# Layer-0 start-up: input projection from the raw, unnormalised input with gain-scaled weights, deferred RMS factor, and explicit instruction order on three engines

A Trainium2 kernel in Tile, reviewed for correctness before it was run.

## The reference

~~~python
import jax, jax.numpy as jnp
from jax import lax
import numpy as np
D_MODEL = 1024
BATCH = 1
SEQ = 256
DEPTH = 2
MLA_HEADS = 8
MLA_NOPE = 64
MLA_ROPE = 32
MLA_V = 64
MLA_Q_RANK = 256
MLA_KV_RANK = 128
Q_BLOCK = 128
CONV_CH = 512
CONV_WIDTH = 31
RET_HEADS = 4
RET_DK = 128
RET_DV = 256
RET_CHUNK = 128
FFN_HIDDEN = -(-8 * D_MODEL // (3 * 256)) * 256
N_BRANCH = 3
ROPE_BASE = 10000.0
EPS = 1e-6
IN_SPLITS = (MLA_Q_RANK, MLA_KV_RANK, MLA_ROPE, 2 * CONV_CH,
             RET_HEADS * RET_DK, RET_HEADS * RET_DK, RET_HEADS * RET_DV, RET_HEADS * RET_DV,
             N_BRANCH * D_MODEL)
IN_COLS = (MLA_Q_RANK + MLA_KV_RANK + MLA_ROPE + 2 * CONV_CH + 2 * RET_HEADS * RET_DK
           + 2 * RET_HEADS * RET_DV + N_BRANCH * D_MODEL)
kernel_name = "hybrid_mla_conformer_retention_encoder"
def rms_norm(x, g):
    xf = x.astype(jnp.float32)
    y = xf * lax.rsqrt(jnp.mean(xf * xf, -1, keepdims=True) + EPS)
    return (y * g.astype(jnp.float32)).astype(x.dtype)
def layer_norm(x, g, b):
    xf = x.astype(jnp.float32)
    mu = jnp.mean(xf, -1, keepdims=True)
    var = jnp.mean(jnp.square(xf - mu), -1, keepdims=True)
    y = (xf - mu) * lax.rsqrt(var + EPS)
    return (y * g.astype(jnp.float32) + b.astype(jnp.float32)).astype(x.dtype)
def rope_tables(positions, dim):
    inv = ROPE_BASE ** (-jnp.arange(0, dim, 2, dtype=jnp.float32) / dim)
    ang = positions.astype(jnp.float32)[..., None] * inv
    return jnp.cos(ang), jnp.sin(ang)
def apply_rope(x, cos, sin):
    if x.ndim == 4:
        cos, sin = cos[:, :, None, :], sin[:, :, None, :]
    cos, sin = cos.astype(x.dtype), sin.astype(x.dtype)
    x1, x2 = jnp.split(x, 2, axis=-1)
    return jnp.concatenate([x1 * cos - x2 * sin, x2 * cos + x1 * sin], axis=-1)
def mla_branch(c_q, c_kv, k_pe, cos, sin, q_norm, w_uq, kv_norm, w_ukv, w_o):
    B, S, _ = c_q.shape
    q = (rms_norm(c_q, q_norm) @ w_uq).reshape(B, S, MLA_HEADS, MLA_NOPE + MLA_ROPE)
    q_nope = q[..., :MLA_NOPE]
    q_pe = apply_rope(q[..., MLA_NOPE:], cos, sin)
    kv = (rms_norm(c_kv, kv_norm) @ w_ukv).reshape(B, S, MLA_HEADS, MLA_NOPE + MLA_V)
    k_nope, v = kv[..., :MLA_NOPE], kv[..., MLA_NOPE:]
    k_pe = apply_rope(k_pe, cos, sin)
    scale = (MLA_NOPE + MLA_ROPE) ** -0.5
    nq = S // Q_BLOCK
    qn_b = q_nope.reshape(B, nq, Q_BLOCK, MLA_HEADS, MLA_NOPE).swapaxes(0, 1)
    qp_b = q_pe.reshape(B, nq, Q_BLOCK, MLA_HEADS, MLA_ROPE).swapaxes(0, 1)
    def block(args):
        qn, qp = args
        s = (jnp.einsum('bqhd,bkhd->bhqk', qn, k_nope)
             + jnp.einsum('bqhr,bkr->bhqk', qp, k_pe))
        p = jax.nn.softmax(s.astype(jnp.float32) * scale, axis=-1).astype(v.dtype)
        return jnp.einsum('bhqk,bkhd->bqhd', p, v)
    o = lax.map(block, (qn_b, qp_b))
    o = o.swapaxes(0, 1).reshape(B, S, MLA_HEADS * MLA_V)
    return o @ w_o
def conv_branch(u, w_dw, b_dw, ln_g, ln_b, w_pw):
    a, gate = jnp.split(u, 2, axis=-1)
    a = a * jax.nn.sigmoid(gate)
    y = lax.conv_general_dilated(
        a, w_dw[:, None, :].astype(a.dtype), window_strides=(1,),
        padding=[(CONV_WIDTH // 2, CONV_WIDTH // 2)],
        dimension_numbers=('NWC', 'WIO', 'NWC'), feature_group_count=CONV_CH) + b_dw
    y = jax.nn.silu(layer_norm(y, ln_g, ln_b))
    return y @ w_pw
def retention_direction(q, k, v, log_gamma, strict):
    C = q.shape[3]
    idx = jnp.arange(C, dtype=jnp.float32)
    diff = idx[:, None] - idx[None, :]
    mask = (diff > 0) if strict else (diff >= 0)
    lg = log_gamma[:, None, None]
    decay = jnp.where(mask, jnp.exp(jnp.where(mask, diff, 0.0) * lg), 0.0).astype(q.dtype)
    scores = jnp.einsum('bhnqd,bhnkd->bhnqk', q, k) * decay[None, :, None]
    inner = jnp.einsum('bhnqk,bhnke->bhnqe', scores, v)
    k_dec = k * jnp.exp((C - 1 - idx)[None, :] * log_gamma[:, None]).astype(k.dtype)[None, :, None, :, None]
    u = jnp.einsum('bhnkd,bhnke->nbhde', k_dec, v)
    chunk_decay = jnp.exp(C * log_gamma).astype(u.dtype)[None, :, None, None]
    def step(state, xs):
        q_c, u_c = xs
        out = jnp.einsum('bhqd,bhde->bhqe', q_c, state)
        return chunk_decay * state + u_c, out
    state0 = jnp.zeros(u.shape[1:], u.dtype)
    _, cross = lax.scan(step, state0, (jnp.moveaxis(q, 2, 0), u))
    cross = jnp.moveaxis(cross, 0, 2) * jnp.exp((idx + 1)[None, :] * log_gamma[:, None]).astype(q.dtype)[None, :, None, :, None]
    return inner + cross
def retention_branch(q, k, v, g, cos, sin, decay_logits, gn_g, w_o):
    B, S, _ = q.shape
    nc = S // RET_CHUNK
    q = apply_rope(q.reshape(B, S, RET_HEADS, RET_DK), cos, sin)
    k = apply_rope(k.reshape(B, S, RET_HEADS, RET_DK), cos, sin) * (RET_DK ** -0.5)
    v = v.reshape(B, S, RET_HEADS, RET_DV)
    def chunked(t):
        return t.reshape(B, nc, RET_CHUNK, RET_HEADS, -1).transpose(0, 3, 1, 2, 4)
    def unchunk(t):
        return t.transpose(0, 2, 3, 1, 4).reshape(B, S, RET_HEADS, -1)
    def flip(t):
        return jnp.flip(t, axis=1)
    log_gamma = jax.nn.log_sigmoid(decay_logits.astype(jnp.float32))
    fwd = retention_direction(chunked(q), chunked(k), chunked(v), log_gamma[0], False)
    bwd = retention_direction(chunked(flip(q)), chunked(flip(k)), chunked(flip(v)), log_gamma[1], True)
    o = unchunk(fwd) + flip(unchunk(bwd))
    of = o.astype(jnp.float32)
    mu = jnp.mean(of, -1, keepdims=True)
    var = jnp.mean(jnp.square(of - mu), -1, keepdims=True)
    on = ((of - mu) * lax.rsqrt(var + EPS)).reshape(B, S, RET_HEADS * RET_DV)
    on = (on * gn_g.astype(jnp.float32)).astype(g.dtype)
    return (jax.nn.silu(g) * on) @ w_o
def setup_inputs(seed: int = 0) -> dict:
    key = jax.random.key(seed)
    ks = jax.random.split(key, 32)
    f32 = jnp.float32
    def w(k, shape, fan_in):
        return jax.random.normal(k, shape, f32) * (fan_in ** -0.5)
    def gain(k, shape):
        return 1.0 + 0.02 * jax.random.normal(k, shape, f32)
    def bias(k, shape):
        return 0.02 * jax.random.normal(k, shape, f32)
    L = DEPTH
    x = jax.random.normal(ks[0], (BATCH, SEQ, D_MODEL), f32)
    offset = jax.random.randint(ks[1], (BATCH, 1), 0, SEQ, dtype=jnp.int32)
    positions = offset + jnp.arange(SEQ, dtype=jnp.int32)[None, :]
    k_exp = 5.0 + jnp.arange(RET_HEADS, dtype=f32)
    base_logit = jnp.log(jnp.exp2(k_exp) - 1.0)
    ret_decay_logits = base_logit[None, None, :] + 0.1 * jax.random.normal(ks[2], (L, 2, RET_HEADS), f32)
    return {
        "x": x,
        "positions": positions,
        "ln_mix_pre": gain(ks[3], (L, D_MODEL)),
        "ln_mix_post": gain(ks[4], (L, D_MODEL)),
        "ln_ffn_pre": gain(ks[5], (L, D_MODEL)),
        "ln_ffn_post": gain(ks[6], (L, D_MODEL)),
        "w_in": w(ks[7], (L, D_MODEL, IN_COLS), D_MODEL),
        "mla_q_norm": gain(ks[8], (L, MLA_Q_RANK)),
        "mla_w_uq": w(ks[9], (L, MLA_Q_RANK, MLA_HEADS * (MLA_NOPE + MLA_ROPE)), MLA_Q_RANK),
        "mla_kv_norm": gain(ks[10], (L, MLA_KV_RANK)),
        "mla_w_ukv": w(ks[11], (L, MLA_KV_RANK, MLA_HEADS * (MLA_NOPE + MLA_V)), MLA_KV_RANK),
        "mla_w_o": w(ks[12], (L, MLA_HEADS * MLA_V, D_MODEL), MLA_HEADS * MLA_V),
        "conv_w_dw": w(ks[13], (L, CONV_WIDTH, CONV_CH), CONV_WIDTH),
        "conv_b_dw": bias(ks[14], (L, CONV_CH)),
        "conv_ln_g": gain(ks[15], (L, CONV_CH)),
        "conv_ln_b": bias(ks[16], (L, CONV_CH)),
        "conv_w_pw": w(ks[17], (L, CONV_CH, D_MODEL), CONV_CH),
        "ret_decay_logits": ret_decay_logits,
        "ret_gn_g": gain(ks[18], (L, RET_HEADS * RET_DV)),
        "ret_w_o": w(ks[19], (L, RET_HEADS * RET_DV, D_MODEL), RET_HEADS * RET_DV),
        "w_out": w(ks[20], (L, D_MODEL, D_MODEL), D_MODEL),
        "ffn_w_gate": w(ks[21], (L, D_MODEL, FFN_HIDDEN), D_MODEL),
        "ffn_w_up": w(ks[22], (L, D_MODEL, FFN_HIDDEN), D_MODEL),
        "ffn_w_down": w(ks[23], (L, FFN_HIDDEN, D_MODEL), FFN_HIDDEN),
    }
def reference(x, positions, ln_mix_pre, ln_mix_post, ln_ffn_pre, ln_ffn_post, w_in,
              mla_q_norm, mla_w_uq, mla_kv_norm, mla_w_ukv, mla_w_o,
              conv_w_dw, conv_b_dw, conv_ln_g, conv_ln_b, conv_w_pw,
              ret_decay_logits, ret_gn_g, ret_w_o, w_out,
              ffn_w_gate, ffn_w_up, ffn_w_down):
    B, S, _ = x.shape
    points = np.cumsum(IN_SPLITS)[:-1].tolist()
    cos_m, sin_m = rope_tables(positions, MLA_ROPE)
    cos_r, sin_r = rope_tables(positions, RET_DK)
    for l in range(DEPTH):
        h = rms_norm(x, ln_mix_pre[l])
        proj = h @ w_in[l]
        c_q, c_kv, k_pe, conv_u, r_q, r_k, r_v, r_g, gate_logits = jnp.split(proj, points, axis=-1)
        y_mla = mla_branch(c_q, c_kv, k_pe, cos_m, sin_m, mla_q_norm[l], mla_w_uq[l],
                           mla_kv_norm[l], mla_w_ukv[l], mla_w_o[l])
        y_conv = conv_branch(conv_u, conv_w_dw[l], conv_b_dw[l], conv_ln_g[l], conv_ln_b[l], conv_w_pw[l])
        y_ret = retention_branch(r_q, r_k, r_v, r_g, cos_r, sin_r, ret_decay_logits[l],
                                 ret_gn_g[l], ret_w_o[l])
        gates = jax.nn.sigmoid(gate_logits).reshape(B, S, N_BRANCH, D_MODEL)
        merged = gates[:, :, 0] * y_mla + gates[:, :, 1] * y_conv + gates[:, :, 2] * y_ret
        x = x + rms_norm(merged @ w_out[l], ln_mix_post[l])
        h = rms_norm(x, ln_ffn_pre[l])
        f = (jax.nn.silu(h @ ffn_w_gate[l]) * (h @ ffn_w_up[l])) @ ffn_w_down[l]
        x = x + rms_norm(f, ln_ffn_post[l])
    return x
_drawn_inputs = setup_inputs
def setup_inputs(seed=0):
    import zlib
    import numpy as np
    out = dict(_drawn_inputs(seed))
    spreads = {}
    factors = {'ln_ffn_post': 3.134,
     'mla_q_norm': 8.0,
     'mla_kv_norm': 8.0,
     'conv_ln_g': 10.522,
     'conv_ln_b': 10.286,
     'ret_gn_g': 12.221}
    for name, (base, spread) in spreads.items():
        noise = np.random.default_rng([zlib.crc32(name.encode()), seed]).standard_normal(out[name].shape)
        drawn = base * np.exp(spread * noise) if base else spread * noise
        out[name] = __import__('jax').numpy.asarray(drawn.astype(out[name].dtype))
    for name, factor in factors.items():
        out[name] = (out[name] * factor).astype(out[name].dtype)
    return out
~~~

## The kernel before

This version passed the check below.

Parts that the change does not touch are left out, as marked.

~~~python
from contextlib import ExitStack
import concourse.bass as bass
import concourse.tile as tile
from concourse import mybir
from concourse.masks import make_identity
from concourse._compat import with_exitstack
F32 = mybir.dt.float32
F32R = mybir.dt.float32r
BF16 = mybir.dt.bfloat16
I32 = mybir.dt.int32
AF = mybir.ActivationFunctionType
ALU = mybir.AluOpType
AX = mybir.AxisListType
P = 128
D = 1024
SEQ = 256
NB = SEQ // P
DEPTH = 2
KT = D // P
LAG = 5
N_BRANCH = 3
NOPS = 0
TAPS = 2
NHI = 9
NLO = 8
NRAW = 5
WARM = 10
FFN = 2816
FT = FFN // P
EPS = 1e-6
MH, NOPE, ROPE, MV = 8, 64, 32, 64
QK = NOPE + ROPE
QR, KVR = 256, 128
RH, DK, DV = 4, 128, 256
CH, CW = 512, 31
PADW = SEQ + CW - 1
C_A = 0
C_CONV = QR + KVR + ROPE
C_RQ = C_CONV + 2 * CH
C_RK = C_RQ + RH * DK
C_RV = C_RK + RH * DK
C_RG = C_RV + RH * DV
C_GATE = C_RG + RH * DV
INV2PI = 0.15915494309189535
MAGIC = 12582912.0
PI = 3.1415925
TWO_PI_1 = 6.28125
TWO_PI_2 = 0.00193500518798828125
TWO_PI_3 = 3.0199159819567e-07
@with_exitstack
def tile_hybrid_encoder(
    ctx: ExitStack,
    tc: tile.TileContext,
    x: bass.AP,
    positions: bass.AP,
    ln_mix_pre: bass.AP,
    ln_mix_post: bass.AP,
    ln_ffn_pre: bass.AP,
    ln_ffn_post: bass.AP,
    w_in: bass.AP,
    mla_q_norm: bass.AP,
    mla_w_uq: bass.AP,
# ... lines 63 to 74 left out
    ffn_w_gate: bass.AP,
    ffn_w_up: bass.AP,
    ffn_w_down: bass.AP,
    inv_col: bass.AP,
    inv_row: bass.AP,
    rel: bass.AP,
    out: bass.AP,
):
    nc = tc.nc
    V, S, G, T = nc.vector, nc.scalar, nc.gpsimd, nc.tensor
    cst = ctx.enter_context(tc.tile_pool(name="cst", bufs=1))
    wp = ctx.enter_context(tc.tile_pool(name="wp", bufs=8))
    act = ctx.enter_context(tc.tile_pool(name="act", bufs=1))
    sm = ctx.enter_context(tc.tile_pool(name="sm", bufs=5))
    pacc = ctx.enter_context(tc.tile_pool(name="pacc", bufs=4, space=bass.MemoryType.PSUM))
    ptp = ctx.enter_context(tc.tile_pool(name="ptp", bufs=4, space=bass.MemoryType.PSUM))
    def big(name, dt=F32):
        return act.tile([P, 2048], dt, tag="big", name=name, bufs=6)
    def mid(name):
        return act.tile([P, 1024], F32, tag="mid", name=name, bufs=5)
    def half(name):
        return act.tile([P, 512], F32, tag="half", name=name, bufs=7)
    def acc():
        return pacc.tile([P, 512], F32, tag="acc", name="acc")
    def tp():
        return ptp.tile([P, 512], F32, tag="tp", name="tp")
    xs = cst.tile([P, NB, D], F32, tag="xs", name="xs")
    grow1 = mid("grow1")
    nc.sync.dma_start(grow1[0:1, :], ln_mix_pre[0:1, :])
    nc.sync.dma_start(xs[:, 0, :], x[0, 0:P, :])
    ones = cst.tile([1, P], F32, tag="ones", name="ones")
    V.memset(ones, 1.0)
    warm = act.tile([P, 512], BF16, tag="half", name="warm", bufs=7)
    G.memset(warm, 0.0)
    pw = tp()
    gfirst = [acc() for _ in range(2)]
    for i in range(WARM):
        T.matmul(pw, warm[:, :P], warm, start=True, stop=True)
        if i == 3:
            for c in range(2):
                T.matmul(gfirst[c], ones, grow1[0:1, c * 512:(c + 1) * 512], start=True, stop=True)
    ident = cst.tile([P, P], F32, tag="ident", name="ident")
    make_identity(nc, ident)
    nhalf = cst.tile([P, 8], F32, tag="nhalf", name="nhalf")
    G.memset(nhalf, -0.5)
    def rsqrt_eps(out_ap, var_ap):
        G.tensor_scalar(out_ap, var_ap, EPS, None, op0=ALU.add)
        G.tensor_tensor(out_ap, out_ap, nhalf[:, 0:out_ap.shape[-1]], op=ALU.pow)
    def rsqrt_sum(rs, ss):
        G.tensor_scalar(rs, ss[:, 1:2], ss[:, 0:1], EPS, op0=ALU.add, op1=ALU.add)
        G.tensor_tensor(rs, rs, nhalf[:, 0:1], op=ALU.pow)
    vec_steps = []
    pe_steps = []
    def nop():
        pass
    def drain(q, n=None):
        n = len(q) if n is None else min(n, len(q))
        for _ in range(n):
            q.pop(0)()
    def hi_tile():
        return wp.tile([P, 1024], F32R, tag="whi", name="whi", bufs=NHI)
    def lo_tile():
        return wp.tile([P, 1024], F32R, tag="wlo", name="wlo", bufs=NLO)
    def wraw(src, k, c):
        raw = wp.tile([P, 1024], F32, tag="raw", name="raw", bufs=NRAW)
        nc.sync.dma_start(raw[:, :k * c].rearrange("p (k c) -> p k c", k=k),
                          src.rearrange("(k p) c -> p k c", p=P))
        return raw
    def wunit(src, k, c):
        n = k * c
        raw = wraw(src, k, c)[:, :n]
        hi = hi_tile()[:, :n]
        S.copy(hi, raw)
        lo = lo_tile()[:, :n]
        V.tensor_sub(lo, raw, hi.bitcast(F32))
        drain(vec_steps, TAPS)
        return tuple(t.rearrange("p (k c) -> p k c", k=k) for t in (hi, lo))
    def split(hi, lo, src):
        S.copy(hi, src)
        V.tensor_sub(lo, src, hi.bitcast(F32))
    def mm3(o, lh, ll, rh, rl, start, stop):
        T.matmul(o, lh, rh, start=start, stop=False)
        T.matmul(o, lh, rl, start=False, stop=False)
        T.matmul(o, ll, rh, start=False, stop=stop)
    def tok_mm(o, a, b, k0, unit, k, first, last):
        ah, al = a
        wh, wl = unit
        for i in range(k):
            sl = slice(b * P, (b + 1) * P)
            mm3(o, ah[:, k0 + i, sl], al[:, k0 + i, sl], wh[:, i, :], wl[:, i, :],
                first and i == 0, last and i == k - 1)
    def tok_group(w, col, c, a, evac):
        units = [wunit(w[2 * i * P:(2 * i + 2) * P, col:col + c], 2, c) for i in range(4)]
        banks = [acc() for _ in range(NB)]
        for i in range(4):
            for b in range(NB):
                tok_mm(banks[b][:, :c], a, b, 2 * i, units[i], 2, i == 0, i == 3)
            if i == 3:
                for b in range(NB):
                    evac(b, banks[b])
            drain(pe_steps, 1)
    def feat_group(w, col, a, nk, evac):
        ah, al = a
        units = [wunit(w[k0 * P:(k0 + 4) * P, col:col + 256], 4, 256) for k0 in range(0, nk, 4)]
        ps = acc()
        pv = ps.rearrange("p (j n) -> p j n", j=2)
        for j in range(2):
            for k in range(nk):
                wh, wl = units[k // 4]
                js = slice(j * P, (j + 1) * P)
                mm3(pv[:, j, :], wh[:, k % 4, js], wl[:, k % 4, js], ah[:, k, :], al[:, k, :],
                    k == 0, k == nk - 1)
            if j == 1:
                evac(ps)
            if j == 1 or nk == KT:
                drain(pe_steps, 1)
    duals = []
    def dual_group(w, col, evac):
        units = [wunit(w[k0 * P:(k0 + 4) * P, col:col + 256], 4, 256) for k0 in range(0, KT, 4)]
        both = duals[-1]
        for j in range(2):
            js = slice(j * P, (j + 1) * P)
            ps = acc()
            for k in range(KT):
                wh, wl = (u[:, k % 4, js] for u in units[k // 4])
                if k == 0:
                    T.matmul(ps, wh, both[:, k, :], start=True, stop=False)
                T.matmul(ps[:, SEQ:], wl, both[:, k, :SEQ], start=False, stop=False)
                if k:
                    T.matmul(ps, wh, both[:, k, :], start=False, stop=k == KT - 1)
            evac(j, ps)
            drain(pe_steps, 1)
    def gain_tile(src):
        t = mid("gain")
        nc.sync.dma_start(t, src.partition_broadcast(P))
        return t
    def halves():
        return [slice(c * 512, (c + 1) * 512) for c in range(2)]
    def new_hT():
        t = act.tile([P, KT, 2 * SEQ], F32R, tag="hT", name="hT")
        duals.append(t)
        return t[:, :, :SEQ], t[:, :, SEQ:]
    def pre_norm(b, hn, ss, gain, hT):
        rs = sm.tile([P, 1], F32, tag="rs", name="rs")
        rsqrt_sum(rs, ss)
        for c, cs in enumerate(halves()):
            V.scalar_tensor_tensor(hn[:, cs], xs[:, b, cs], rs, gain[c], op0=ALU.mult, op1=ALU.mult)
        def transposes():
            for c in range(2):
                ps = tp()
                for j in range(4):
                    T.transpose(ps[:, j * P:(j + 1) * P], hn[:, (4 * c + j) * P:(4 * c + j + 1) * P], ident)
                pv = ps.rearrange("p (j n) -> p j n", j=4)
                split(hT[0][:, 4 * c:4 * c + 4, b * P:(b + 1) * P],
                      hT[1][:, 4 * c:4 * c + 4, b * P:(b + 1) * P], pv)
        return transposes
    def first_norm(b, gain, hT):
        hn = mid("hn")
        ss = sm.tile([P, 2], F32, tag="ss2", name="ss2")
        S.activation(hn[:, :512], xs[:, b, :512], AF.Square, scale=1.0 / 32.0, accum_out=ss[:, 0:1])
        V.scalar_tensor_tensor(hn[:, 512:], xs[:, b, 512:], 1.0 / D, xs[:, b, 512:],
                               op0=ALU.mult, op1=ALU.mult, accum_out=ss[:, 1:2])
        pre_norm(b, hn, ss, gain, hT)()
    def boundary(b, banks, gpost, gpre, hT):
        fg = mid("fg")
        ss = sm.tile([P, 2], F32, tag="ss2", name="ss2")
        rs = sm.tile([P, 1], F32, tag="rs", name="rs")
        for c, cs in enumerate(halves()):
            jk = half("junk")
            S.activation(jk, banks[c], AF.Square, scale=1.0 / 32.0, accum_out=ss[:, c:c + 1])
            V.tensor_tensor(fg[:, cs], banks[c], gpost[:, cs], op=ALU.mult)
        rsqrt_sum(rs, ss)
        if hT is not None:
            hn = mid("hn")
            s2 = sm.tile([P, 2], F32, tag="ss2", name="ss2")
        for c, cs in enumerate(halves()):
            V.scalar_tensor_tensor(xs[:, b, cs], fg[:, cs], rs, xs[:, b, cs], op0=ALU.mult, op1=ALU.add)
            if hT is not None:
                S.activation(hn[:, cs], xs[:, b, cs], AF.Square, scale=1.0 / 32.0, accum_out=s2[:, c:c + 1])
            else:
                nc.sync.dma_start(out[0, b * P:(b + 1) * P, cs], xs[:, b, cs])
        return None if hT is None else pre_norm(b, hn, s2, [gpre[:, cs] for cs in halves()], hT)
    HR = ROPE // 2
    NA = SEQ + NB * HR
    cosT = cst.tile([P, NA], F32, tag="cosT", name="cosT")
    sinT = cst.tile([P, NA], F32, tag="sinT", name="sinT")
    cosr = cosT[:, SEQ:].rearrange("p (b n) -> p b n", b=NB)
    sinr = sinT[:, SEQ:].rearrange("p (b n) -> p b n", b=NB)
    cosq = cst.tile([P, NB, HR], F32, tag="cosq", name="cosq")
    sinq = cst.tile([P, NB, HR], F32, tag="sinq", name="sinq")
    lg = cst.tile([P, DEPTH * 2 * RH], F32, tag="lg", name="lg")
    relt = cst.tile([P, 512], F32, tag="relt", name="relt")
    kpad = cst.tile([P, NB, QK], F32, tag="kpad", name="kpad")
    G.memset(kpad, 0.0)
    def setup_tables():
        pos_i = cst.tile([P, NB], I32, tag="posi", name="pos_i")
        nc.sync.dma_start(pos_i, positions.rearrange("o (b p) -> p (o b)", p=P),
                          allow_slow_non_contiguous=True)
        pos_r = act.tile([P, 512], I32, tag="half", name="pos_r", bufs=7)[:, :SEQ]
        nc.sync.dma_start(pos_r, positions[0].partition_broadcast(P))
        inv = half("inv")[:, :HR + 1]
        nc.sync.dma_start(inv[:, :1], inv_col)
        nc.sync.dma_start(inv[:, 1:], inv_row.partition_broadcast(P))
        lgt = half("lgt")
        n = DEPTH * 2 * RH
        xl = lgt[:, 0:n]
        nc.sync.dma_start(xl, ret_decay_logits.rearrange("l t h -> (l t h)").partition_broadcast(P))
        nc.sync.dma_start(relt, rel)
        pos = sm.tile([P, NB], F32, tag="pos", name="pos", bufs=1)
        V.tensor_copy(pos, pos_i)
        av = half("ang")[:, :NA]
        tv = half("tmp")[:, :NA]
        V.tensor_copy(av[:, :SEQ], pos_r)
        V.tensor_scalar(av[:, :SEQ], av[:, :SEQ], inv[:, 0:1], None, op0=ALU.mult)
        for b in range(NB):
            V.tensor_scalar(av[:, SEQ + b * HR:SEQ + (b + 1) * HR], inv[:, 1:], pos[:, b:b + 1], None, op0=ALU.mult)
        for dst, shift, off in ((sinT, 0.0, 0.0), (cosT, 0.25, 1.5707963267948966)):
            V.tensor_scalar(tv, av, INV2PI, shift, op0=ALU.mult, op1=ALU.add)
            V.tensor_scalar(tv, tv, MAGIC, None, op0=ALU.add)
            V.tensor_scalar(tv, tv, MAGIC, None, op0=ALU.subtract)
            V.scalar_tensor_tensor(dst, tv, -TWO_PI_1, av, op0=ALU.mult, op1=ALU.add)
            V.scalar_tensor_tensor(dst, tv, -TWO_PI_2, dst, op0=ALU.mult, op1=ALU.add)
            V.scalar_tensor_tensor(dst, tv, -TWO_PI_3, dst, op0=ALU.mult, op1=ALU.add)
            if off:
                V.tensor_scalar(dst, dst, off, None, op0=ALU.add)
            V.tensor_scalar(dst, dst, PI, -PI, op0=ALU.min, op1=ALU.max)
            S.activation(dst, dst, AF.Sin)
        sc = float(QK) ** -0.5
        V.tensor_scalar(cosq, cosr, sc, None, op0=ALU.mult)
        V.tensor_scalar(sinq, sinr, sc, None, op0=ALU.mult)
        u = lgt[:, 16:32]
        s = lgt[:, 32:48]
        s2 = lgt[:, 48:64]
        q = lgt[:, 64:80]
        V.tensor_scalar(u, xl, -1.0, None, op0=ALU.mult)
        V.tensor_tensor(u, u, xl, op=ALU.min)
        S.activation(u, u, AF.Exp)
        V.tensor_scalar(s, u, 2.0, None, op0=ALU.add)
        V.reciprocal(s, s)
        V.tensor_tensor(s, s, u, op=ALU.mult)
        V.tensor_tensor(s2, s, s, op=ALU.mult)
        V.tensor_scalar(q, s2, 1.0 / 17.0, 1.0 / 15.0, op0=ALU.mult, op1=ALU.add)
        for d in (13.0, 11.0, 9.0, 7.0, 5.0, 3.0, 1.0):
            V.tensor_tensor(q, q, s2, op=ALU.mult)
            V.tensor_scalar(q, q, 1.0 / d, None, op0=ALU.add)
        V.tensor_tensor(q, q, s, op=ALU.mult)
        V.tensor_scalar(xl, xl, 0.0, None, op0=ALU.min)
        V.scalar_tensor_tensor(lg, q, -2.0, xl, op0=ALU.mult, op1=ALU.add)
    def rope(dst, src, c, s, tmp):
        h, n = src.shape[1], src.shape[3]
        V.tensor_tensor(dst, src, c.unsqueeze(1).unsqueeze(1).broadcast_to([P, h, 2, n]), op=ALU.mult)
        sb = s.unsqueeze(1).broadcast_to([P, h, n])
        V.tensor_tensor(tmp[:, :, 0, :], src[:, :, 1, :], sb, op=ALU.mult)
        V.tensor_tensor(tmp[:, :, 1, :], src[:, :, 0, :], sb, op=ALU.mult)
        V.tensor_tensor(dst[:, :, 0, :], dst[:, :, 0, :], tmp[:, :, 0, :], op=ALU.subtract)
        V.tensor_tensor(dst[:, :, 1, :], dst[:, :, 1, :], tmp[:, :, 1, :], op=ALU.add)
    hT = new_hT()
    late = None
    def a_unit(win, i):
        return wunit(win[2 * i * P:(2 * i + 2) * P, C_A:C_CONV], 2, C_CONV)
    first_norm(0, gfirst, hT)
    ua = [a_unit(w_in[0], i) for i in range(2)]
    nc.sync.dma_start(xs[:, 1, :], x[0, P:2 * P, :])
    first_norm(1, gfirst, hT)
    for l in range(DEPTH):
        win = w_in[l]
        if l == 0:
            ua += [a_unit(win, i) for i in range(2, 4)]
        else:
            ua = [a_unit(win, i) for i in range(4)]
        uv = [wunit(win[2 * i * P:(2 * i + 2) * P, C_RV:C_RV + 512], 2, 512) for i in range(4)]
        gqkv = half("gqkv")[:, :QR + KVR]
        nc.sync.dma_start(gqkv[:, :QR], mla_q_norm[l].partition_broadcast(P))
        nc.sync.dma_start(gqkv[:, QR:], mla_kv_norm[l].partition_broadcast(P))
        prow = half("prow")
        nc.sync.dma_start(prow[0:CW, :], conv_w_dw[l])
        nc.sync.dma_start(prow[CW:CW + 1, :], conv_b_dw[l:l + 1, :])
        nc.sync.dma_start(prow[CW + 1:CW + 2, :], conv_ln_g[l:l + 1, :])
        nc.sync.dma_start(prow[CW + 2:CW + 3, :], conv_ln_b[l:l + 1, :])
        grow = act.tile([KT, P], F32, tag="grow", name="grow")
        nc.sync.dma_start(grow, ret_gn_g[l].rearrange("(k p) -> k p", p=P))
        cT = big("cT", F32R)
        cTh, cTl = (cT[:, i * 768:(i + 1) * 768].rearrange("p (k n) -> p k n", k=3) for i in range(2))
        kT = big("kT").rearrange("p (h n) -> p h n", h=MH)
        vrh, vrl = (big(n, F32R).rearrange("p (b n) -> p b n", b=NB) for n in ("vrh", "vrl"))
        rqT = mid("rqT").rearrange("p (h n) -> p h n", h=RH)
        rkT = mid("rkT").rearrange("p (h n) -> p h n", h=RH)
        V4 = "p (h j n) -> p h j n"
        def ret_rope(dstT, g):
            def f(ps):
                pv = ps.rearrange("p (j n) -> p j n", j=2)
                t = half("rt").rearrange("p (j n) -> p j n", j=2)
                d = dstT[:, 2 * g:2 * g + 2, :]
                R = DK // 2
                V.tensor_tensor(d, pv, cosT[:, :SEQ].unsqueeze(1).broadcast_to([P, 2, SEQ]), op=ALU.mult)
                sb = sinT[:, :SEQ].unsqueeze(1).broadcast_to([P, 2, SEQ])
                V.tensor_tensor(t[:R], pv[R:], sb[R:], op=ALU.mult)
                V.tensor_tensor(t[R:], pv[:R], sb[:R], op=ALU.mult)
                V.tensor_tensor(d, d, t, op=ALU.add)
            return f
        def latent(pa, b):
            cn = half("cn")
            ss = sm.tile([P, 2], F32, tag="ss2", name="ss2")
            S.activation(cn[:, :QR], pa[:, :QR], AF.Square, scale=1.0 / 16.0, accum_out=ss[:, 0:1])
            S.activation(cn[:, QR:QR + KVR], pa[:, QR:QR + KVR], AF.Square,
                         scale=float(KVR) ** -0.5, accum_out=ss[:, 1:2])
            rs = sm.tile([P, 2], F32, tag="rs2", name="rs2")
            rsqrt_eps(rs, ss)
            V.scalar_tensor_tensor(cn[:, :QR], pa[:, :QR], rs[:, 0:1], gqkv[:, :QR],
                                   op0=ALU.mult, op1=ALU.mult)
            V.scalar_tensor_tensor(cn[:, QR:QR + KVR], pa[:, QR:QR + KVR], rs[:, 1:2], gqkv[:, QR:],
                                   op0=ALU.mult, op1=ALU.mult)
            tk = sm.tile([P, ROPE], F32, tag="tk", name="tk", bufs=2)
            rope(kpad[:, b, NOPE:].rearrange(V4, h=1, j=2),
                 pa[:, QR + KVR:C_CONV].rearrange(V4, h=1, j=2),
                 cosr[:, b, :], sinr[:, b, :], tk.rearrange(V4, h=1, j=2))
            def f():
                pc = tp()
                for j in range(3):
                    T.transpose(pc[:, j * P:(j + 1) * P], cn[:, j * P:(j + 1) * P], ident)
                T.transpose(pc[:QK, 3 * P:4 * P], kpad[:, b, :], ident)
                S.copy(kT[NOPE:QK, :, b * P:(b + 1) * P],
                       pc[NOPE:QK, 3 * P:4 * P].unsqueeze(1).broadcast_to([ROPE, MH, P]))
                split(cTh[:, :, b * P:(b + 1) * P], cTl[:, :, b * P:(b + 1) * P],
                      pc[:, :3 * P].rearrange("p (j n) -> p j n", j=3))
            return f
        pas = [acc() for _ in range(NB)]
        pvs = [acc() for _ in range(NB)]
        for c, b in ((0, 0), (0, 1), (1, 0), (1, 1)) if l == 0 else ((0, 0), (1, 0), (0, 1), (1, 1)):
            for i in range(4):
                if c == 0:
                    tok_mm(pas[b][:, :C_CONV], hT, b, 2 * i, ua[i], 2, i == 0, i == 3)
                else:
                    tok_mm(pvs[b], hT, b, 2 * i, uv[i], 2, i == 0, i == 3)
                if c == 1 and b == 0 and late is not None and 4 + i == LAG:
                    late()
            if c == 1:
                split(vrh[:, b, :512], vrl[:, b, :512], pvs[b])
        if l == 0:
            setup_tables()
        ccol = act.tile([P, 4, 34], F32, tag="ccol", name="ccol")
        gcol = act.tile([P, KT], F32, tag="gcol", name="gcol")
        def columns():
            pcol = tp()
            for j in range(4):
                T.transpose(pcol[:, j * 34:(j + 1) * 34], prow[0:34, j * P:(j + 1) * P], ident[:34, :34])
            T.transpose(pcol[:, 136:136 + KT], grow, ident[:KT, :KT])
            pcv = pcol[:, :4 * 34].rearrange("p (j n) -> p j n", j=4)
            V.tensor_copy(ccol[:, :, CW:], pcv[:, :, CW:])
            V.tensor_scalar(ccol[:, :, :CW], pcv[:, :, :CW], 0.5, None, op0=ALU.mult)
            V.tensor_copy(gcol, pcol[:, 136:136 + KT])
        pe_steps.append(columns)
        for b in range(NB):
            pe_steps.append(latent(pas[b], b))
        apad = act.tile([P, 4, PADW], F32, tag="apad", name="apad")
        H = CW // 2
        G.memset(apad[:, :, 0:H], 0.0)
        G.memset(apad[:, :, H + SEQ:], 0.0)
        for g in range(2):
            th = half("th")
            feat_group(win, C_CONV + CH + 256 * g, hT, KT,
                       lambda ps: S.activation(th, ps, AF.Tanh, scale=0.5))
            feat_group(win, C_CONV + 256 * g, hT, KT, lambda ps: V.scalar_tensor_tensor(
                apad[:, 2 * g:2 * g + 2, H:H + SEQ], th.rearrange("p (j n) -> p j n", j=2), 1.0,
                ps.rearrange("p (j n) -> p j n", j=2), op0=ALU.add, op1=ALU.mult))
        cacc = mid("cacc").rearrange("p (j n) -> p j n", j=4)
        def tap(j, w):
            def f():
                src = apad[:, j, w:w + SEQ]
                if w == 0:
                    V.tensor_scalar(cacc[:, j, :], src, ccol[:, j, 0:1], ccol[:, j, CW:CW + 1],
                                    op0=ALU.mult, op1=ALU.add)
                else:
                    V.scalar_tensor_tensor(cacc[:, j, :], src, ccol[:, j, w:w + 1], cacc[:, j, :],
                                           op0=ALU.mult, op1=ALU.add)
            return f
        for j in range(4):
            for w in range(CW):
                vec_steps.append(tap(j, w))
        drain(pe_steps)
        qT = big("qT").rearrange("p (h n) -> p h n", h=MH)
        vtok = mid("vtok").rearrange("p (b h d) -> p b h d", b=NB, h=MH)
        QC = MH * QK // 2
        sc = float(QK) ** -0.5
        upe = hi_tile(), lo_tile()
        upv = [t[:, :512].rearrange("p (k h d) -> p k h d", k=2, h=MH) for t in upe]
        un = []
        for c in range(2):
            rv = wraw(mla_w_uq[l][:, c * QC:(c + 1) * QC], 2, QC)[:, :2 * QC].rearrange("p (k h d) -> p k h d", k=2, h=4)
            u = hi_tile(), lo_tile()
            uv = [t[:, :512].rearrange("p (k h d) -> p k h d", k=2, h=4) for t in u]
            for k in range(2):
                split(uv[0][:, k], uv[1][:, k], rv[:, k, :, :NOPE])
                split(upv[0][:, k, 4 * c:4 * c + 4], upv[1][:, k, 4 * c:4 * c + 4], rv[:, k, :, NOPE:])
            un.append([t[:, :512].rearrange("p (k c) -> p k c", k=2) for t in u])
        upe = [t[:, :512].rearrange("p (k c) -> p k c", k=2) for t in upe]
        rv = wraw(mla_w_ukv[l], 1, 1024).rearrange("p (h t d) -> p t h d", h=MH, t=2)
        u = hi_tile(), lo_tile()
        uv = [t.rearrange("p (t h d) -> p t h d", t=2, h=MH) for t in u]
        for t in range(2):
            split(uv[0][:, t], uv[1][:, t], rv[:, t])
        uk, uw = ([t[:, i * 512:(i + 1) * 512].rearrange("p (k c) -> p k c", k=1) for t in u] for i in range(2))
        def up_T(dst, u, ug, a, k0, nk, scale):
            def f():
                pq = acc()
                for j in range(2):
                    for k in range(nk):
                        js = slice(ug * 256 + j * P, ug * 256 + (j + 1) * P)
                        mm3(pq[:, j * SEQ:(j + 1) * SEQ], u[0][:, k, js], u[1][:, k, js],
                            a[0][:, k0 + k, :], a[1][:, k0 + k, :], k == 0, k == nk - 1)
                pv = pq.rearrange("p (j n) -> p j n", j=2)
                for i in range(2):
                    S.activation(dst[:NOPE, i::2, :], pv[i * NOPE:(i + 1) * NOPE], AF.Copy, scale=scale)
            return f
        qpe = half("qpe").rearrange("p (b c) -> p b c", b=NB)
        pq = acc()
        for b in range(NB):
            tok_mm(pq[:, b * 256:(b + 1) * 256], (cTh, cTl), b, 0, upe, 2, True, True)
        for b in range(NB):
            tq = half("tq")[:, :256]
            V5 = "p (h j n) -> p h j n"
            rope(qpe[:, b].rearrange(V5, h=MH, j=2), pq[:, b * 256:(b + 1) * 256].rearrange(V5, h=MH, j=2),
# ... lines 497 to 501 left out
        for b in range(NB):
            pk = acc()
            tok_mm(pk, (cTh, cTl), b, 2, uw, 1, True, True)
            S.copy(vtok[:, b].rearrange("p h d -> p (h d)"), pk)
        def qpe_T():
            pt = tp()
            for g in range(2):
                for b in range(NB):
                    T.transpose(pt[:, g * SEQ + b * P:g * SEQ + (b + 1) * P], qpe[:, b, g * P:(g + 1) * P], ident)
            pv = pt.rearrange("p (g n) -> p g n", g=2)
            for i in range(4):
                S.copy(qT[NOPE:QK, i::4, :], pv[i * ROPE:(i + 1) * ROPE])
        pe_steps.append(qpe_T)
        for g in range(2):
            feat_group(win, C_RQ + g * 256, hT, KT, ret_rope(rqT, g))
        for g in range(2):
            feat_group(win, C_RK + g * 256, hT, KT, ret_rope(rkT, g))
        oTr = big("oTr", F32R)
        oTh = oTr[:, :1024].rearrange("p (k n) -> p k n", k=4)
        oTl = oTr[:, 1024:].rearrange("p (k n) -> p k n", k=4)
        NPR = MH // 2
        pTs, pes = {}, {}
        def mla_b(pr):
            def f():
                for b in range(NB):
                    ps = tp()
                    for j in range(2):
                        T.matmul(ps[:, j * SEQ:(j + 1) * SEQ], qT[:QK, 2 * pr + j, b * P:(b + 1) * P],
                                 kT[:QK, 2 * pr + j, :], start=True, stop=True)
                    nm = sm.tile([P, 2], F32, tag="nm", name="nm")
                    V.reduce_max(nm, ps.rearrange("p (j n) -> p j n", j=2), axis=AX.X, negate=True)
                    pe = half("pe")
                    sme = sm.tile([P, 2], F32, tag="sme", name="sme")
                    for j in range(2):
                        js = slice(j * SEQ, (j + 1) * SEQ)
                        S.activation(pe[:, js], ps[:, js], AF.Exp, bias=nm[:, j:j + 1],
                                     accum_out=sme[:, j:j + 1])
                    V.reciprocal(sme, sme)
                    for j in range(2):
                        js = slice(j * SEQ, (j + 1) * SEQ)
                        S.activation(pe[:, js], pe[:, js], AF.Copy, scale=sme[:, j:j + 1])
                    pes[pr, b] = pe
            return f
        def mla_c(pr):
            def f():
                pT = mid("pT").rearrange("p (h k n) -> p h k n", h=2, k=2)
                pTs[pr] = pT
                for b in range(NB):
                    pe = pes.pop((pr, b))
                    pt = tp()
                    for jk in range(4):
                        T.transpose(pt[:, jk * P:(jk + 1) * P], pe[:, jk * P:(jk + 1) * P], ident)
                    S.copy(pT[:, :, :, b * P:(b + 1) * P],
                           pt.rearrange("p (h k n) -> p h k n", h=2, k=2))
            return f
        def mla_d(pr):
            def f():
                pT = pTs.pop(pr)
                po = tp()
                for k in range(NB):
                    for j in range(2):
# ... lines 563 to 566 left out
        for t in range(NPR + 2):
            for d, stage in ((0, mla_b), (1, mla_c), (2, mla_d)):
                if 0 <= t - d < NPR:
                    pe_steps.append(stage(t - d))
        gs = big("gs").rearrange("p (b n) -> p b n", b=NB)
        tok_group(win, C_RV + 512, 512, hT, lambda b, ps: split(vrh[:, b, 512:], vrl[:, b, 512:], ps))
        for c, cs in enumerate(halves()):
            tok_group(win, C_RG + c * 512, 512, hT, lambda b, ps: S.activation(gs[:, b, cs], ps, AF.Silu))
        drain(pe_steps)
        onT = []
        sTs, ons = {}, {}
        def ret_a(h):
            def f():
                dec = half("dec")
                hf, hb = l * 2 * RH + h, (l * 2 + 1) * RH + h
                S.activation(dec[:, 0:256], relt[:, 0:256], AF.Exp, scale=lg[:, hb:hb + 1])
                S.activation(dec[:, 256:512], relt[:, 256:512], AF.Exp, scale=lg[:, hf:hf + 1])
                V.tensor_tensor(dec[:, P:2 * P], dec[:, P:2 * P], dec[:, 2 * P:3 * P], op=ALU.mult)
                ps = tp()
                for k in range(NB):
                    T.matmul(ps[:, k * SEQ:(k + 1) * SEQ], rkT[:, h, k * P:(k + 1) * P], rqT[:, h, :],
                             start=True, stop=True)
                sT = half("sT")
                dv = dec.rearrange("p (i n) -> p i n", i=4)
                for k in range(NB):
                    ks = slice(k * SEQ, (k + 1) * SEQ)
                    V.scalar_tensor_tensor(sT[:, ks].rearrange("p (i n) -> p i n", i=2),
                                           ps[:, ks].rearrange("p (i n) -> p i n", i=2),
                                           float(DK) ** -0.5, dv[:, 1::2, :] if k == 0 else dv[:, 0:2, :],
                                           op0=ALU.mult, op1=ALU.mult)
                sh = act.tile([P, 512], F32R, tag="half", name="sTh", bufs=7)
                sl = act.tile([P, 512], F32R, tag="half", name="sTl", bufs=7)
# ... lines 599 to 601 left out
        def ret_b(h):
            def f():
                sh, sl = sTs.pop(h)
                po = tp()
                for b in range(NB):
                    for k in range(NB):
                        ks = slice(k * SEQ + b * P, k * SEQ + (b + 1) * P)
                        hs = slice(h * DV, (h + 1) * DV)
                        mm3(po[:, b * DV:(b + 1) * DV], sh[:, ks], sl[:, ks], vrh[:, k, hs], vrl[:, k, hs],
                            k == 0, k == NB - 1)
                st = sm.tile([P, NB, 6], F32, tag="st", name="st")
                mv = sm.tile([P, NB, 2], F32, tag="mv", name="mv")
# ... lines 614 to 616 left out
                rs = sm.tile([P, 2], F32, tag="rs2", name="rs2")
                rsqrt_eps(rs, mv[:, :, 1])
                on = half("on")
                for b in range(NB):
                    bs = slice(b * DV, (b + 1) * DV)
                    V.scalar_tensor_tensor(on[:, bs], po[:, bs], mv[:, b, 0:1], gs[:, b, h * DV:(h + 1) * DV],
                                           op0=ALU.subtract, op1=ALU.mult)
                    S.activation(on[:, bs], on[:, bs], AF.Copy, scale=rs[:, b:b + 1])
                ons[h] = on
# ... lines 626 to 651 left out
        def conv_a(b):
            def f():
# ... lines 654 to 656 left out
                st = sm.tile([P, 6], F32, tag="st1", name="st1")
                mv = sm.tile([P, 2], F32, tag="mv1", name="mv1")
                V.bn_stats(st, pt)
                V.bn_aggr(mv, st)
                rs = sm.tile([P, 1], F32, tag="rs", name="rs")
# ... lines 662 to 686 left out
        branches = ((0, mla_w_o[l], (oTh, oTl), 4), (2, ret_w_o[l], onT, 8), (1, conv_w_pw[l], sT2, 4))
        def tok_pair(w, col, a, nk, evac):
            units = [wunit(w[2 * i * P:(2 * i + 2) * P, col:col + 512], 2, 512) for i in range(nk // 2)]
            banks = [acc() for _ in range(NB)]
# ... lines 691 to 792 left out
        LAST = 4
        NP = FT // 2
        banks = [[acc() for _ in range(2)] for _ in range(NB)]
        def down_unit(i, cs):
            return wunit(ffn_w_down[l][2 * i * P:(2 * i + 2) * P, cs], 2, 512)
        for i in range(NP - LAST):
# ... lines 799 to 815 left out
_INS = ["x", "positions", "ln_mix_pre", "ln_mix_post", "ln_ffn_pre", "ln_ffn_post", "w_in",
# ... lines 817 to 820 left out
_OUTS = [((1, SEQ, D), "float32")]
# ... lines 822 to 830 left out
def kernel(**inputs):
# ... lines 832 to 839 left out
    for name, a in named:
        a = _np.ascontiguousarray(a)
        arrays[f"in_{name}_dram"] = a
        args.append(nc.dram_tensor(f"in_{name}_dram", a.shape, _mybir.dt.from_np(a.dtype), kind="ExternalInput").ap())
    for i, (shape, dtype) in enumerate(_OUTS):
        dt = _mybir.dt.from_np(_np.dtype(dtype))
        args.append(nc.dram_tensor(f"out_{i}_dram", shape, dt, kind="ExternalOutput").ap())
# ... lines 847 to 852 left out
~~~

## The change

The first layer no longer waits for the RMS norm before its first matmuls. The raw x is transposed and split into high and low F32R parts, the norm gain is folded into the weight rows as a per-partition scale, and the per-token RMS factor is applied when the latent and value banks leave PSUM. The normalised hT is still built, a little later, for the remaining projections. Chains of NoSync edges keep PE, ACT and DVE issuing the start-up work in the written order, and the warm-up is cut to seven matmuls plus one filler.

~~~diff
--- before.py
+++ after.py
@@ -23,9 +23,9 @@
 TAPS = 2
 NHI = 9
 NLO = 8
 NRAW = 5
-WARM = 10
+WARM = 7
 FFN = 2816
 FT = FFN // P
 EPS = 1e-6
 MH, NOPE, ROPE, MV = 8, 64, 32, 64
@@ -98,22 +98,27 @@
         return pacc.tile([P, 512], F32, tag="acc", name="acc")
     def tp():
         return ptp.tile([P, 512], F32, tag="tp", name="tp")
     xs = cst.tile([P, NB, D], F32, tag="xs", name="xs")
-    grow1 = mid("grow1")
-    nc.sync.dma_start(grow1[0:1, :], ln_mix_pre[0:1, :])
     nc.sync.dma_start(xs[:, 0, :], x[0, 0:P, :])
-    ones = cst.tile([1, P], F32, tag="ones", name="ones")
-    V.memset(ones, 1.0)
+    g8 = act.tile([KT, P], F32, tag="grow", name="g8")
+    nc.sync.dma_start(g8, ln_mix_pre[0].rearrange("(k p) -> k p", p=P))
+    class Line:
+        def __init__(self):
+            self.last = None
+        def __call__(self, ins):
+            if self.last is not None:
+                tc.add_manual_dep(ins.ins, self.last, mybir.DependencyInfo(
+                    mybir.DependencyClass.NoSync, mybir.DependencyReason.DATA), reason="order")
+            self.last = ins.ins.name
+    inPE, inACT, inDVE = Line(), Line(), Line()
     warm = act.tile([P, 512], BF16, tag="half", name="warm", bufs=7)
     G.memset(warm, 0.0)
     pw = tp()
-    gfirst = [acc() for _ in range(2)]
-    for i in range(WARM):
-        T.matmul(pw, warm[:, :P], warm, start=True, stop=True)
-        if i == 3:
-            for c in range(2):
-                T.matmul(gfirst[c], ones, grow1[0:1, c * 512:(c + 1) * 512], start=True, stop=True)
+    def keep_busy(n):
+        for _ in range(n):
+            inPE(T.matmul(pw, warm[:, :P], warm, start=True, stop=True))
+    keep_busy(WARM)
     ident = cst.tile([P, P], F32, tag="ident", name="ident")
     make_identity(nc, ident)
     nhalf = cst.tile([P, 8], F32, tag="nhalf", name="nhalf")
     G.memset(nhalf, -0.5)
@@ -213,10 +218,12 @@
     def new_hT():
         t = act.tile([P, KT, 2 * SEQ], F32R, tag="hT", name="hT")
         duals.append(t)
         return t[:, :, :SEQ], t[:, :, SEQ:]
-    def pre_norm(b, hn, ss, gain, hT):
+    def pre_norm(b, hn, ss, gain, hT, first=False):
         rs = sm.tile([P, 1], F32, tag="rs", name="rs")
+        if first:
+            factors.append(rs)
         rsqrt_sum(rs, ss)
         for c, cs in enumerate(halves()):
             V.scalar_tensor_tensor(hn[:, cs], xs[:, b, cs], rs, gain[c], op0=ALU.mult, op1=ALU.mult)
         def transposes():
@@ -227,15 +234,33 @@
                 pv = ps.rearrange("p (j n) -> p j n", j=4)
                 split(hT[0][:, 4 * c:4 * c + 4, b * P:(b + 1) * P],
                       hT[1][:, 4 * c:4 * c + 4, b * P:(b + 1) * P], pv)
         return transposes
+    def plain_T(b, c, u):
+        ps = tp()
+        for j in range(4):
+            inPE(T.transpose(ps[:, j * P:(j + 1) * P], xs[:, b, (4 * c + j) * P:(4 * c + j + 1) * P], ident))
+        hi, lo = (t[:, 4 * c:4 * c + 4, b * P:(b + 1) * P] for t in u)
+        pv = ps.rearrange("p (j n) -> p j n", j=4)
+        inACT(S.copy(hi, pv))
+        return lambda: inDVE(V.tensor_sub(lo, pv, hi.bitcast(F32)))
+    def scaled_unit(src, k0, c, col, line=True):
+        raw = wraw(src, 2, c).rearrange("p (k c) -> p k c", k=2) if c == 512 else \
+            wraw(src, 2, c)[:, :2 * c].rearrange("p (k c) -> p k c", k=2)
+        hi, lo = (t[:, :2 * c].rearrange("p (k c) -> p k c", k=2) for t in (hi_tile(), lo_tile()))
+        for k in range(2):
+            inACT(S.activation(hi[:, k, :], raw[:, k, :], AF.Copy, scale=col[:, k0 + k:k0 + k + 1]))
+        for k in range(2):
+            inDVE(V.scalar_tensor_tensor(lo[:, k, :], raw[:, k, :], col[:, k0 + k:k0 + k + 1],
+                                         hi[:, k, :].bitcast(F32), op0=ALU.mult, op1=ALU.subtract))
+        return hi, lo
     def first_norm(b, gain, hT):
         hn = mid("hn")
         ss = sm.tile([P, 2], F32, tag="ss2", name="ss2")
-        S.activation(hn[:, :512], xs[:, b, :512], AF.Square, scale=1.0 / 32.0, accum_out=ss[:, 0:1])
-        V.scalar_tensor_tensor(hn[:, 512:], xs[:, b, 512:], 1.0 / D, xs[:, b, 512:],
-                               op0=ALU.mult, op1=ALU.mult, accum_out=ss[:, 1:2])
-        pre_norm(b, hn, ss, gain, hT)()
+        inACT(S.activation(hn[:, :512], xs[:, b, :512], AF.Square, scale=1.0 / 32.0, accum_out=ss[:, 0:1]))
+        inDVE(V.scalar_tensor_tensor(hn[:, 512:], xs[:, b, 512:], 1.0 / D, xs[:, b, 512:],
+                                     op0=ALU.mult, op1=ALU.mult, accum_out=ss[:, 1:2]))
+        return pre_norm(b, hn, ss, [gain[:, cs] for cs in halves()], hT, True)
     def boundary(b, banks, gpost, gpre, hT):
         fg = mid("fg")
         ss = sm.tile([P, 2], F32, tag="ss2", name="ss2")
         rs = sm.tile([P, 1], F32, tag="rs", name="rs")
@@ -331,19 +356,58 @@
     hT = new_hT()
     late = None
     def a_unit(win, i):
         return wunit(win[2 * i * P:(2 * i + 2) * P, C_A:C_CONV], 2, C_CONV)
-    first_norm(0, gfirst, hT)
-    ua = [a_unit(w_in[0], i) for i in range(2)]
-    nc.sync.dma_start(xs[:, 1, :], x[0, P:2 * P, :])
-    first_norm(1, gfirst, hT)
+    def fast_first(pas):
+        pg = tp()
+        inPE(T.transpose(pg[:, :KT], g8, ident[:KT, :KT]))
+        col = act.tile([P, KT], F32, tag="gcol", name="pcol")
+        inDVE(V.tensor_copy(col, pg[:, :KT]))
+        u = [big(n, F32R).rearrange("p (k n) -> p k n", k=KT) for n in ("uTh", "uTl")]
+        units = []
+        def unit(i):
+            units.append(scaled_unit(w_in[0][2 * i * P:(2 * i + 2) * P, C_A:C_CONV], 2 * i, C_CONV, col))
+        def products(i, b, what):
+            o = pas[b][:, :C_CONV]
+            for k in range(2):
+                t = u[what == "lh"][:, 2 * i + k, b * P:(b + 1) * P]
+                inPE(T.matmul(o, t, units[i][what == "hl"][:, k, :], start=i == 0 and k == 0 and what == "hh",
+                              stop=i == 3 and k == 1 and what == "hl"))
+        lo = plain_T(0, 0, u)
+        lo()
+        unit(0)
+        lo = plain_T(0, 1, u)
+        lo()
+        nc.sync.dma_start(xs[:, 1, :], x[0, P:2 * P, :])
+        keep_busy(1)
+        products(0, 0, "hh")
+        products(0, 0, "lh")
+        for c in range(2):
+            plain_T(1, c, u)()
+        products(0, 0, "hl")
+        for what in ("hh", "lh", "hl"):
+            products(0, 1, what)
+        for i in range(1, 4):
+            unit(i)
+            for b in range(NB):
+                for what in ("hh", "lh"):
+                    products(i, b, what)
+            for b in range(NB):
+                products(i, b, "hl")
+        return u, col
+    factors = []
     for l in range(DEPTH):
         win = w_in[l]
+        pas = [acc() for _ in range(NB)]
+        pvs = [acc() for _ in range(NB)]
         if l == 0:
-            ua += [a_unit(win, i) for i in range(2, 4)]
+            uT, pcol = fast_first(pas)
+            uv = [scaled_unit(win[2 * i * P:(2 * i + 2) * P, C_RV:C_RV + 512], 2 * i, 512, pcol) for i in range(4)]
+            gain = gain_tile(ln_mix_pre[0])
+            first = [first_norm(b, gain, hT) for b in range(NB)]
         else:
             ua = [a_unit(win, i) for i in range(4)]
-        uv = [wunit(win[2 * i * P:(2 * i + 2) * P, C_RV:C_RV + 512], 2, 512) for i in range(4)]
+            uv = [wunit(win[2 * i * P:(2 * i + 2) * P, C_RV:C_RV + 512], 2, 512) for i in range(4)]
         gqkv = half("gqkv")[:, :QR + KVR]
         nc.sync.dma_start(gqkv[:, :QR], mla_q_norm[l].partition_broadcast(P))
         nc.sync.dma_start(gqkv[:, QR:], mla_kv_norm[l].partition_broadcast(P))
         prow = half("prow")
@@ -397,11 +461,23 @@
                        pc[NOPE:QK, 3 * P:4 * P].unsqueeze(1).broadcast_to([ROPE, MH, P]))
                 split(cTh[:, :, b * P:(b + 1) * P], cTl[:, :, b * P:(b + 1) * P],
                       pc[:, :3 * P].rearrange("p (j n) -> p j n", j=3))
             return f
-        pas = [acc() for _ in range(NB)]
-        pvs = [acc() for _ in range(NB)]
-        for c, b in ((0, 0), (0, 1), (1, 0), (1, 1)) if l == 0 else ((0, 0), (1, 0), (0, 1), (1, 1)):
+        if l == 0:
+            for b in range(NB):
+                sa = half("sa")[:, :C_CONV]
+                S.activation(sa, pas[b][:, :C_CONV], AF.Copy, scale=factors[b])
+                pas[b] = sa
+            for i in range(4):
+                for b in range(NB):
+                    tok_mm(pvs[b], uT, b, 2 * i, uv[i], 2, i == 0, i == 3)
+                if i % 2:
+                    first[i // 2]()
+            for b in range(NB):
+                vh, vl = vrh[:, b, :512], vrl[:, b, :512]
+                S.activation(vh, pvs[b], AF.Copy, scale=factors[b])
+                V.scalar_tensor_tensor(vl, pvs[b], factors[b], vh.bitcast(F32), op0=ALU.mult, op1=ALU.subtract)
+        for c, b in () if l == 0 else ((0, 0), (1, 0), (0, 1), (1, 1)):
             for i in range(4):
                 if c == 0:
                     tok_mm(pas[b][:, :C_CONV], hT, b, 2 * i, ua[i], 2, i == 0, i == 3)
                 else:
~~~

## The check

The check is the build for the chip, then a run in the instruction-level simulator with its race detector on. The run must end, and the outputs must be finite and agree with the reference within bounds. The ways it can end:

A. it passes
B. a data race: two accesses to the same memory (SBUF, PSUM or DRAM) that nothing orders, a PSUM bank conflict among them
C. a semaphore race: a wait that different increments can meet, or an increment or clear that is not ordered with a wait and can change what the wait sees
D. deadlock or hang: instructions wait on each other for ever, whether the build finds the cycle, the simulator stops, or the run times out
E. NaN or inf turns up in an output or on the way
F. wrong values: finite, but they differ from the reference by more than the check allows
G. a read of memory that was never written or still holds another tile's data, or an access out of bounds
H. the build refuses the kernel: no space, an operand or instruction that the hardware rules do not allow, or a check of the builder such as low-precision accumulation
I. the chip stops the program with an error

## The review, before the run

**Algebra.** The reference computes `(x * rs * g) @ w`, which equals `rs * (x @ (g * w))` because rs is per token. `g8` is `[k, p]`, so its transpose gives `col[p, k]` = gain of feature `k*128+p`. `scaled_unit` reads raw row `2*i*P + k*P + p` with `col[:, k0 + k]` and `k0 = 2*i`, so the indices agree. Low parts are `raw*col - hi` and `pvs*factor - vh`, the same residual scheme as before. `u[what == "lh"]` and `units[i][what == "hl"]` give xh·wh, xl·wh and xh·wl, the three terms of `mm3`.

**PSUM accumulation.** `products` sets start only at i=0, k=0, "hh", once per `pas` bank, and that product comes first for each b. Stop falls at i=3, k=1, "hl", which is last. Each output is 416 columns in its own bank. Filler matmuls and transposes go to tp banks, so no `start` clears an open group.

**PSUM slots.** tp has four: `pw`, `pg`, T(0,0) and T(0,1) fill them. T(1,0) needs one back; `pg` returns after the `col` copy and `pw` after `keep_busy(1)`, both earlier in the order. acc has four: two `pas` and two `pvs`. The conv groups wait for `pas`, which the `sa` copies free. In layer 1 the `acc()` calls merely move earlier; first writes keep their order.

**SBUF slots.**
- big (6): uTh, uTl, vrh, vrl, kT, cT fill it. qT takes a slot once the `pvs` matmuls release uT, and nothing those matmuls need lies behind qT.
- whi 9, wlo 8: four A units and four V units make exactly 8. raw (5) recycles after each hi/lo pair.
- mid (5): gain and two hn tiles.
- grow and gcol (1 each): `g8` is released by its transpose, and `pcol` by the last V unit. `columns()` writes gcol later and does not hold up either.
- rs (5): two factors stay live until the V evacuation.

**The tight tag is half (7 slots).** First writes run warm, gqkv, prow, sa0, sa1, pos_r, inv, lgt, ang, tmp, cn0, cn1. With warm released, the seven slots hold gqkv, prow, sa0, sa1, pos_r, inv and lgt when ang is due. In strict program order this would stop: gqkv and sa are freed only after cn and the rope, which stand after ang, and the rope needs the tables.

However, the lgt chain, from `V.tensor_scalar(u, xl, -1.0, ...)` to the write of `lg`, touches neither ang nor tmp. It can be scheduled ahead and frees lgt. `columns()` likewise frees prow without needing the tables. ang then takes a slot; its first write reads pos_r for the last time, so tmp can take that one. inv and the later releases can serve cn0 and cn1. There is no cycle.

**Order lines.** Every edge points from a later instruction to an earlier one on the same engine, in program order, so the edges alone form no cycle. No neighbouring pair on the ACT or DVE line is also a producer and consumer, so a NoSync edge cannot stand in for a needed wait. PE neighbours that share a bank rely on PE's program order.

**Cross-engine pairs.** In `plain_T`, DVE reads `ps` only after ACT wrote `hi`, since `hi` is an input of the subtraction. The V evacuation has the same shape. The DMA of `xs[:, 1, :]` is written before its readers. All are ordinary tracked tile accesses.

**Reads and dtypes.** `sa` is written over all 416 columns that `latent` reads. hT is fully written by `first[0]` and `first[1]` before the conv groups. DVE takes at most one PSUM input. In `rsqrt_sum`, GpSimd touches only `rs`, `ss` and constants. F32R outputs come from rounding writes as before.

**Remaining doubts.** `scale=factors[b]` passes a whole `[P, 1]` tile, as the DVE scalar already does. The deleted `ones` might be named in omitted code, which seems unlikely. Least trust goes to the half tag, which now depends on reordering to get through `setup_tables`.

A 0.78, B 0.03, C 0.01, D 0.08, E 0.01, F 0.03, G 0.01, H 0.04, I 0.01

Forecast: A.

## The result

The version passed the check. It also gave the right result on a Trainium2 chip.

## Which parts matter

Each of these was run through the same check:

- the change without its part at lines 234 to 237 (from `S.activation(hn[:, :512], xs[:, b, :512], AF.Square, scale=1.0 / 32.0,`) of the kernel before: was refused by the build ("AssertionError: scalar_tensor_tensor partition size mismatch: AP[0] has 128 partitions, AP[2] has 1024 partitions /   line 924, in kernel: tile_hybrid_encoder(tc, *args) /   line 406, in tile_hybrid_encoder: first = [first_norm(b, gain, hT) for b in range(NB)]")

## Why

The run settles that the whole version builds, shows no race in the simulator, and gives right values. One run with a part left out also exists. The rest below is read from the code.

**Shape of the gain.** Before the change, `gain` was the list `gfirst` of two PSUM banks, so `gain[c]` in `pre_norm` named a bank. Now it is one tile from `gain_tile(ln_mix_pre[0])`, 128 by 1024. The edit passes `[gain[:, cs] for cs in halves()]`, which makes it a list of column halves again. With the old lines kept, `gain[c]` picks one partition's row, and the build stopped with "AP[0] has 128 partitions, AP[2] has 1024 partitions". That edit is therefore required. The same lines also pass `True`, so that `factors` is filled, and return the transposes uncalled for `first[i // 2]()`. The build stopped before those two mattered, so they were not tested apart.

**Deferred factor.** The gain belongs to a feature, which is a row of the weight, and the RMS factor belongs to a token, which is a row of the output. `scale=col[:, k0 + k:k0 + k + 1]` with `k0 = 2*i` matches weight rows `(2*i + k)*128 + p`. The factor reaches both consumers: `sa` for the latents, and `vh` and `vl` for the values. Leaving it off the values or the rotary key columns of `sa` would change the numbers by that factor; the other latent columns are RMS-normalised again in `latent`, so there it would nearly cancel (not run).

**Accumulation in `pas`.** `start=i == 0 and k == 0 and what == "hh"` is true once per bank, on the first matmul into it, and stop is true once, on the last. The Trainium skill, page "PSUM — Partial Sum Buffer", says the first matmul's flag clears the written bits over the whole bank in the quadrants it writes. Dropping `what == "hh"` would let the first "lh" product overwrite the "hh" sum (not run). Transposes and the filler matmul write tp banks, so they cannot clear an open `pas` group.

**PSUM slots.** `pw`, `pg` and the two transposes of block 0 take all four tp slots. The first transpose of block 1 needs one back. `inDVE(V.tensor_copy(col, pg[:, :KT]))` frees `pg`, and `keep_busy(1)` frees `pw`; both stand earlier in the code.

**SBUF slots.** Four A units and four V units use exactly the eight `wlo` slots. The half tag is the tightest. With `warm` released, `gqkv`, `prow`, `sa` twice, `pos_r`, `inv` and `lgt` hold all seven, and `ang` comes next in first-write order. In code order, `ang` stands after those seven. The latents, which release `gqkv` and `sa`, stand later, and their rope needs the tables made from `ang`. The wait does not close, because two holders can leave without `ang`: `lgt` after the write of `lg`, and `prow` after `columns()`. The build succeeded, so some such release was found; which one is not shown. Had both depended on the tables, the waits would have formed a cycle (not run).

**Order lines.** Each `Line` edge runs from a chained instruction to the chained one before it on the same engine, in code order. On ACT and DVE, no chained neighbours are producer and consumer, so no data wait depends on a NoSync edge. On PE, neighbours do share a bank, and matmuls complete in program order there. Whether a NoSync edge on a true dependence would suppress a wait is not settled by these runs.

**Cross-engine reads.** In `plain_T`, the subtraction reads `hi`, so DVE touches the bank only after ACT has finished its copy.

## On a chip

This version also gave the right result on a Trainium2 chip, so its values there are not in question. A simulator pass leaves open whether seven warm-up matmuls and one filler keep the PE clock up: the Trainium skill, page "TensorE: Matmul & The Clock Gate", ties the clock to a free-running window of activity, and no timing is shown.

## The review in hindsight

The forecast was right. The deciding step was the count of the half tag: the review listed the seven holders in first-write order, saw that strict program order would stop, and then found that the lgt chain "touches neither ang nor tmp". That answered the most serious suspicion with lines of code, although the review still put its least trust there, and which release the scheduler used stays unknown.

One gap is real. The review never checked the new form of `gain` in `first_norm`, which is the one place that the run with a part left out shows to be necessary. `gain` changed from a list of banks to a tile while `pre_norm` still indexes it as `gain[c]`, and only `[gain[:, cs] for cs in halves()]` reconciles the two. Comparing `gain_tile` with `gain[c]` would have closed it in a line.

## What to carry to other kernels

When an argument changes from a list of tiles to one tile, check every place that indexes it: `gain[c]` on a tile selects a partition, and the build here refused exactly that. When the products of one sum are reordered in a PSUM bank, confirm that the start flag is true only on the first matmul of that sum, and that no other start falls in the same quadrants of the bank while the sum is open, because it clears the written bits of the whole bank in the quadrants written. When new tiles join a shared tag, list the holders in first-write order and find one that can leave without the waiter.
